# A change to a kernel

A Trainium2 kernel in Tile. Each change is traced through the code before it is run; then its result is given, and at the end why.

## The inputs

From the reference program:

~~~python
D_MODEL = 1024
BATCH = 1
SEQ = 256
DEPTH = 2
GRID_W = 64
CTX_LEN = 256
N_HEADS_A = 4
HEAD_DIM_A = 64
V_DIM_A = 2 * HEAD_DIM_A
ATTN_WIDTH = N_HEADS_A * V_DIM_A
SSM_WIDTH = D_MODEL // 2
SSM_GROUP = 16
SSM_GROUPS = SSM_WIDTH // SSM_GROUP
SSM_STATE = 64
D_FF = 4 * D_MODEL
Q_COLS = N_HEADS_A * 2 * HEAD_DIM_A
K_COLS = N_HEADS_A * 2 * HEAD_DIM_A
V_COLS = ATTN_WIDTH
U_COLS = SSM_WIDTH
G_COLS = 2 * D_MODEL
IN_SPLITS = (Q_COLS, Q_COLS + K_COLS, Q_COLS + K_COLS + V_COLS, Q_COLS + K_COLS + V_COLS + U_COLS)
IN_COLS = Q_COLS + K_COLS + V_COLS + U_COLS + G_COLS
Q_BLOCK = 128
ROPE_BASE = 10000.0
ROPE_AXIS_DIM = HEAD_DIM_A // 2
N_FREQ = ROPE_AXIS_DIM // 2
NORM_EPS = 1e-6
kernel_name = "hybrid_diffattn_s5_dit_trunk"
_drawn_inputs = setup_inputs
def setup_inputs(seed: int = 0) -> dict:
    key = jax.random.key(seed)
    ks = iter(jax.random.split(key, 40))
    def nrm(shape, std):
        return jax.random.normal(next(ks), shape, jnp.float32) * std
    D, G, P, Hg = D_MODEL, SSM_GROUPS, SSM_STATE, SSM_GROUP
    log_lo, log_hi = math.log(1e-3), math.log(1e-1)
    return {
        "x": nrm((BATCH, SEQ, D), 1.0),
        "c": nrm((BATCH, D), 1.0),
        "ctx": nrm((BATCH, CTX_LEN, D), 1.0),
        "c_ctx": nrm((D,), 1.0),
        "ada_w": nrm((DEPTH, D, 6 * D), 0.5 * D ** -0.5),
        "ada_b": nrm((DEPTH, 6 * D), 0.02),
        "norm_g": 1.0 + nrm((DEPTH, 4, D), 0.02),
        "w_in": nrm((DEPTH, D, IN_COLS), D ** -0.5),
        "gate_b": nrm((DEPTH, G_COLS), 0.02),
        "lam_qk": nrm((DEPTH, 4, HEAD_DIM_A), 0.1),
        "subln_g": 1.0 + nrm((DEPTH, V_DIM_A), 0.02),
        "w_br_a": nrm((DEPTH, ATTN_WIDTH, D), ATTN_WIDTH ** -0.5),
        "ssm_a_re": -0.5 * jnp.exp(nrm((DEPTH, 2, G, P), 0.05)),
        "ssm_a_im": jnp.pi * jnp.arange(P, dtype=jnp.float32) + nrm((DEPTH, 2, G, P), 0.01),
        "ssm_b_re": nrm((DEPTH, 2, G, P, Hg), (2 * Hg) ** -0.5),
        "ssm_b_im": nrm((DEPTH, 2, G, P, Hg), (2 * Hg) ** -0.5),
        "ssm_c_re": nrm((DEPTH, 2, G, Hg, P), (2 * P) ** -0.5),
        "ssm_c_im": nrm((DEPTH, 2, G, Hg, P), (2 * P) ** -0.5),
        "ssm_log_dt": log_lo + (log_hi - log_lo) * jax.random.uniform(next(ks), (DEPTH, 2, G), jnp.float32),
        "ssm_d": nrm((DEPTH, SSM_WIDTH), 0.5),
        "w_glu": nrm((DEPTH, SSM_WIDTH, SSM_WIDTH), SSM_WIDTH ** -0.5),
        "b_glu": nrm((DEPTH, SSM_WIDTH), 0.02),
        "w_br_s": nrm((DEPTH, SSM_WIDTH, D), SSM_WIDTH ** -0.5),
        "w_out": nrm((DEPTH, D, D), D ** -0.5),
        "w_mlp1": nrm((DEPTH, D, D_FF), D ** -0.5),
        "b_mlp1": nrm((DEPTH, D_FF), 0.02),
        "w_mlp2": nrm((DEPTH, D_FF, D), D_FF ** -0.5),
        "b_mlp2": nrm((DEPTH, D), 0.02),
    }
def setup_inputs(seed=0):
    import zlib
    import numpy as np
    out = dict(_drawn_inputs(seed))
    spreads = {}
    factors = {'norm_g': 3.332,
     'gate_b': 8.0,
     'lam_qk': 3.576,
     'subln_g': 6.556,
     'ssm_a_re': 200.0,
     'ssm_a_im': 23.504,
     'ssm_b_re': 131.056,
     'ssm_b_im': 123.104,
     'ssm_c_re': 131.616,
     'ssm_c_im': 126.752,
     'ssm_log_dt': 81.392,
     'w_glu': 3.566,
     'b_glu': 45.636,
     'b_mlp1': 6.52,
     'b_mlp2': 29.528}
    for name, (base, spread) in spreads.items():
        noise = np.random.default_rng([zlib.crc32(name.encode()), seed]).standard_normal(out[name].shape)
        drawn = base * np.exp(spread * noise) if base else spread * noise
        out[name] = jnp.asarray(drawn.astype(out[name].dtype))
    for name, factor in factors.items():
        out[name] = (out[name] * factor).astype(out[name].dtype)
    return out
~~~

## The kernel

This version passes the check below. Parts that the changes do not touch are left out, as marked.

~~~python
import math
from contextlib import ExitStack
import numpy as np
import concourse.bass as bass
import concourse.tile as tile
from concourse import mybir
F32 = mybir.dt.float32
F32R = mybir.dt.float32r
BF = mybir.dt.bfloat16
I32 = mybir.dt.int32
AF = mybir.ActivationFunctionType
OP = mybir.AluOpType
AX = mybir.AxisListType
D = 1024
DEPTH = 2
GRID_W = 64
NTOK = 256
NH = 4
NG = 32
HG = 16
NSTATE = 64
T = 8
NCH = NTOK // T
EPS = 1e-6
NUNIT = 114
U_U, U_K, U_V, U_Q, U_GA, U_GLU, U_GS, U_OUT, U_MLP = 0, 4, 8, 12, 16, 28, 30, 42, 50
V_GATE, V_B1, V_BGLU, V_D, V_SUB, NVEC = 0, 16, 48, 52, 56, 57
MAGIC = 12582912.0
def trunk(tc, I, out):
    nc = tc.nc
    ctx = ExitStack()
    with ctx:
        P = lambda name, bufs, **k: ctx.enter_context(tc.tile_pool(name=name, bufs=bufs, **k))
        const = P("const", 1)
        act = P("act", 15)
        rawp = P("raw", 3)
        wp = P("w", 4)
        xp = P("xp", 3)
        mid = P("mid", 6)
        rowp = P("row", 3)
        small = P("small", 6)
        scn = P("scn", 2)
        perl = P("perl", 2)
        chk = P("chk", 1)
        dram = P("dram", 1, space=bass.MemoryType.DRAM)
        pa_ = P("pa", 4, space=bass.MemoryType.PSUM)
        pb_ = P("pb", 2, space=bass.MemoryType.PSUM)
        pc_ = P("pc", 2, space=bass.MemoryType.PSUM)
        V, A, G, PE, S = nc.vector, nc.scalar, nc.gpsimd, nc.tensor, nc.sync
        def shaped(t, shape):
            n = 1
            for s in shape:
                n *= s
            v = t[:, :n]
            if len(shape) == 1:
                return v
            names = "abcde"[:len(shape)]
            return v.rearrange("p (" + " ".join(names) + ") -> p " + " ".join(names),
                               **{c: s for c, s in zip(names, shape)})
        def slot(shape, dt=F32, name="a"):
            return shaped(act.tile([128, 2048], dt, name=name, tag="a"), shape)
        def m2(n=512, dt=F32, name="m"):
            return mid.tile([128, 512], dt, name=name, tag="m")[:, :n]
        def xtile(name="x"):
            return xp.tile([128, 1024], F32, name=name, tag="x")
        def bank(name="mm"):
            return pa_.tile([128, 512], F32, name=name, tag="mm")
        def bbank(name="bb"):
            return pb_.tile([128, 512], F32, name=name, tag="bb")
        def tbank(name="tr"):
            return pc_.tile([128, 512], F32, name=name, tag="tr")
        def f(ap):
            return ap.bitcast(F32)
        def split(hi, lo, src):
            A.activation(hi, src, AF.Copy)
            V.tensor_tensor(lo, src, f(hi), op=OP.subtract)
        def mm3(ps, sh, sl, mh, ml, first, last):
            PE.matmul(ps, sh, mh, start=first, stop=False)
            PE.matmul(ps, sh, ml, start=False, stop=False)
            PE.matmul(ps, sl, mh, start=False, stop=last)
        order = []
        for L in range(DEPTH):
            order += [(L, i) for i in range(U_U, U_V)] + [(L, i) for i in range(U_Q, U_GA)]
            order += [(L, i) for i in range(U_V, U_Q)]
# ... lines 85 to 94 left out
                if g < 7:
                    seq += [U_MLP + 8 * g + 8 + 2 + i for i in range(2)]
            order[mo:] = [(L, i) for i in seq]
        ready = {}
        pos = [0]
        def prefetch(n):
            while pos[0] < len(order) and len(ready) < n:
                L, i = order[pos[0]]
                pos[0] += 1
                raw = rawp.tile([128, 1024], F32, name="raw", tag="raw")
                S.dma_start(out=raw, in_=I["wts"][L, i])
                hi = wp.tile([128, 1024], F32R, name="whi", tag="whi")
                lo = wp.tile([128, 1024], F32R, name="wlo", tag="wlo")
                split(hi, lo, raw)
                ready[L, i] = (hi, lo)
        def unit(L, i, ahead=2):
            prefetch(1)
            assert (L, i) in ready, ((L, i), list(ready))
            u = ready.pop((L, i))
            prefetch(ahead)
            return u
        def uview(u, a):
            return [t.rearrange("p (a c) -> p a c", a=a) for t in u]
        cc = const.tile([128, 8, 2], F32, name="cc")
        S.dma_start(out=cc, in_=I["cc"])
        ident = const.tile([128, 128], F32, name="ident")
        rope = const.tile([128, 2, 256], F32, name="rope")
        vecs = [perl.tile([128, NVEC], F32, name="vec") for L in range(DEPTH)]
        junk = const.tile([128, 512], BF, name="junk")
        def sumsq(src, ss):
            A.activation(junk[:, :src.shape[-1]], src, AF.Square, accum_out=ss)
        def rsq(v, n):
            R = small.tile([128, 6, 4], F32, name="rsq")
# ... lines 128 to 131 left out
            for i in range(3):
                if n == 1:
                    V.tensor_scalar(t, h, y, y, op0=OP.mult, op1=OP.mult)
                else:
                    V.tensor_tensor(t, y, y, op=OP.mult)
                    V.tensor_tensor(t, t, h, op=OP.mult)
# ... lines 138 to 141 left out
        def rms2(srcs):
            ss = small.tile([128, 4], F32, name="ss", tag="ss")
            sumsq(srcs[0], ss[:, 0:1])
            V.tensor_scalar(ss[:, 2:3], ss[:, 0:1], 1.0 / D, EPS, op0=OP.mult, op1=OP.add)
            sumsq(srcs[1], ss[:, 1:2])
            V.scalar_tensor_tensor(ss[:, 3:4], ss[:, 1:2], 1.0 / D, ss[:, 2:3], op0=OP.mult, op1=OP.add)
            return rsq(ss[:, 3:4], 1)
        cs = const.tile([128, 8, 32], F32, name="cs")
        V.memset(cs, 0.0)
        th = small.tile([128, 8, 2], F32, name="thc")
        A.activation(th, cc, AF.Tanh, scale=0.5)
        V.tensor_scalar(th, th, 0.5, 0.5, op0=OP.mult, op1=OP.add)
        V.tensor_tensor(cs[:, :, 0:2], cc, th, op=OP.mult)
        mods, rows = {}, {}
        def ada_gen(L, g):
            ps = bank("ada")
            for k in range(8):
                for jp in range(2):
                    raw = rawp.tile([128, 1024], F32, name="raw", tag="raw")
                    S.dma_start(out=raw, in_=I["ada_w"][L, k * 128:(k + 1) * 128,
                                                       g * 2048 + jp * 1024:g * 2048 + (jp + 1) * 1024])
                    for jj in range(2):
                        j = 2 * jp + jj
                        PE.matmul(ps[32 * j:32 * j + 32, :], cs[:, k, :], raw[:, jj * 512:(jj + 1) * 512],
                                  start=(k == 0), stop=(k == 7))
                yield
            ab = m2(name="ab")
            gr = m2(name="gr")
            S.dma_start(out=ab, in_=I["adab"][L, :, g])
            S.dma_start(out=gr, in_=I["grow"][L, :, g])
            R = rowp.tile([128, 512], F32, name="row", tag="row")
            V.tensor_tensor(R, ps, ab, op=OP.add)
            lo, hi = slice(0, 64), slice(64, 128)
            if g == 0:
                V.scalar_tensor_tensor(R[hi], R[hi], 1.0, gr[hi], op0=OP.add, op1=OP.mult)
            elif g == 1:
                V.tensor_tensor(R[lo], R[lo], gr[lo], op=OP.mult)
            else:
                V.scalar_tensor_tensor(R[lo], R[lo], 1.0, gr[lo], op0=OP.add, op1=OP.mult)
                V.tensor_tensor(R[hi], R[hi], gr[hi], op=OP.mult)
            pt = tbank("modt")
            for cb in range(4):
                PE.transpose(pt[:, cb * 128:(cb + 1) * 128], R[:, cb * 128:(cb + 1) * 128], ident)
            mt = perl.tile([128, 4, 4, 2], F32, name=f"mod{g}")
            V.tensor_copy(mt, pt.rearrange("p (cb j w) -> p j cb w", cb=4, j=4)[:, :, :, 0:2])
            mods[L, g] = mt.rearrange("p j cb v -> p (j cb) v")
            rows[L, g] = R
            yield
        def gate_rep(L, which, vs):
            R, j0 = (rows[L, 1], 0) if which == 0 else (rows[L, 2], 2)
            gg = slot([2, 1024], name="gg")
            for v in vs:
                for j in range(2):
                    ps = tbank("ggp")
                    r = 32 * (j0 + j) + v
                    PE.matmul(ps, ident[:, r:r + 1].to_broadcast([128, 128]), R, start=True, stop=True)
                    A.activation(gg[:, v, j * 512:(j + 1) * 512], ps, AF.Copy)
            return gg
        ssmt = {}
        def vt(n, eng, o, a, b, op):
            eng.tensor_tensor(o, a, b, op=op)
        def ssm_params(L):
            tb = slot([2048], name="sq")
            q = tb[:, 0:960].rearrange("p (n g) -> p n g", g=32)
            S.dma_start(out=q[:, 0:3], in_=I["sa"][L])
            cnt = [3]
            def new():
                cnt[0] += 1
                return q[:, cnt[0] - 1]
            def ts(o, a, s1, s2, o0, o1):
                V.tensor_scalar(o, a, s1, s2, op0=o0, op1=o1)
            def stt(o, a, s, b, o0, o1):
                V.scalar_tensor_tensor(o, a, s, b, op0=o0, op1=o1)
            def tt(o, a, b, op):
                V.tensor_tensor(o, a, b, op=op)
            MU, AD, SU = OP.mult, OP.add, OP.subtract
# ... lines 218 to 220 left out
            def exp_(x, e, em1):
# ... lines 222 to 231 left out
                stt(e, t3, 1.0, s, AD, MU)
                if em1 is not None:
                    tt(t4, t3, s, MU)
                    ts(em1, s, -1.0, None, AD, OP.bypass)
# ... lines 236 to 244 left out
            c1 = 6.28125
            c2 = float(np.round((2 * math.pi - c1) * 2 ** 21) / 2 ** 21)
            c3 = 2 * math.pi - c1 - c2
            ts(t0, phi, 1.0 / (2 * math.pi), MAGIC, MU, AD)
# ... lines 249 to 274 left out
            ts(Lr[:, 1], lm, 1.0, None, AD, OP.bypass)
            den, wr, wi = new(), new(), new()
            tt(t0, re, re, MU)
            tt(t1, im, im, MU)
# ... lines 279 to 282 left out
            tt(t0, t0, t1, AD)
            tt(wr, t0, den, MU)
            tt(t0, Li[:, 1], re, MU)
            tt(t1, lm, im, MU)
            tt(t0, t0, t1, SU)
            tt(wi, t0, den, MU)
            for n in (1, 2, 4):
                w = q[:, 22:22 + n]
                w2 = q[:, 26:26 + n]
                br = Lr[:, n:n + 1].to_broadcast([128, n, 32])
                bi = Li[:, n:n + 1].to_broadcast([128, n, 32])
                xr, xi = Lr[:, 1:1 + n], Li[:, 1:1 + n]
                yr, yi = Lr[:, n + 1:2 * n + 1], Li[:, n + 1:2 * n + 1]
                tt(w, xr, br, MU)
                tt(w2, xi, bi, MU)
                tt(yr, w, w2, SU)
                tt(w, xr, bi, MU)
                tt(w2, xi, br, MU)
                tt(yi, w, w2, AD)
            pcs = slot([640], name="pc")
            pc = pcs[:, 0:512].rearrange("p (r k g) -> p r k g", r=2, k=8)
            pw_ = pcs[:, 512:640].rearrange("p (n g) -> p n g", n=4)
            for r, LL in ((0, Lr), (1, Li)):
                V.tensor_copy(pc[0:64, r], LL[0:64, 0:8])
                V.tensor_copy(pc[64:128, r], LL[64:128, 0:8][:, ::-1])
            ar = perl.tile([128, 2, 2, 32], F32, name="ar")
            V.tensor_copy(ar[:, 0], Lr[:, 8:9].to_broadcast([128, 2, 32]))
            V.tensor_copy(ar[:, 1, 0], Li[:, 8])
            V.tensor_scalar(ar[:, 1, 1], Li[:, 8], -1.0, None, op0=MU)
            for n, src in enumerate((wr, wi, Lr[:, 1], Li[:, 1])):
                V.tensor_copy(pw_[:, n], src)
            ssmt[L] = dict(pc=pc, ar=ar, wr=pw_[:, 0], wi=pw_[:, 1], lr=pw_[:, 2], li=pw_[:, 3])
            ssmt[L]["et"] = [dram.tile([128, 8, 2, 128], F32, name=f"et{L}_{c}") for c in range(4)]
            ssmt[L]["cl"] = [dram.tile([128, 8, 2, 128], F32, name=f"cl{L}_{c}") for c in range(4)]
            ssmt[L]["kd"] = dram.tile([16, 32, 240], F32, name=f"kd{L}")
            yield
        def cmul(o, pr, pi, br, bi, n, engs, sign, shape):
            t = xtile("cm").rearrange("p (g s h) -> p g s h", g=shape[0], s=shape[1])
            e1, e2 = engs
            e1.tensor_tensor(o, pr, br, op=OP.mult)
            e2.tensor_tensor(t, pi, bi, op=OP.mult)
            e1.tensor_tensor(o, o, t, op=sign)
        def ssm_chunk(L, c):
            z = ssmt[L]
            g8 = slice(8 * c, 8 * c + 8)
            bc = chk.tile([128, 2, 8, 16], F32, name="bch")
            cch = chk.tile([128, 2, 8, 16], F32, name="cch")
            S.dma_start(out=bc, in_=I["sb"][L, :, :, g8])
            S.dma_start(out=cch, in_=I["sc"][L, :, :, g8])
            b2 = chk.tile([128, 2, 9, 16], F32, name="b2")
            b3 = chk.tile([128, 2, 8, 16], F32, name="b3")
            V.memset(b2[:, :, 8], 0.0)
            sh = [128, 8, 16]
            def bcast(a):
                return a[:, g8][:, :, None].to_broadcast(sh)
            t = m2(128, name="t").rearrange("p (g h) -> p g h", g=8)
            wr, wi, lr, li = (bcast(z[n]) for n in ("wr", "wi", "lr", "li"))
            br, bi = b2[:, 0, 0:8], b2[:, 1, 0:8]
            V.tensor_tensor(br, bc[:, 0], wr, op=OP.mult)
            V.tensor_tensor(t, bc[:, 1], wi, op=OP.mult)
            V.tensor_tensor(br, br, t, op=OP.subtract)
            V.tensor_tensor(bi, bc[:, 1], wr, op=OP.mult)
            V.tensor_tensor(t, bc[:, 0], wi, op=OP.mult)
            V.scalar_tensor_tensor(bi, bi, -1.0, t, op0=OP.mult, op1=OP.subtract)
            V.tensor_tensor(b3[:, 0], br, lr, op=OP.mult)
            V.tensor_tensor(t, bi, li, op=OP.mult)
            V.tensor_tensor(b3[:, 0], b3[:, 0], t, op=OP.add)
            V.tensor_tensor(b3[:, 1], bi, lr, op=OP.mult)
            V.tensor_tensor(t, br, li, op=OP.mult)
            V.tensor_tensor(b3[:, 1], b3[:, 1], t, op=OP.subtract)
            E = slot([2, 8, 128], name="E")
            pcg = z["pc"][:, :, :, g8]
            full = [128, 8, 8, 16]
            def pw(r, rev):
                a = pcg[:, r]
                if rev:
                    a = a[:, ::-1]
                return a.rearrange("p s g -> p g s")[:, :, :, None].to_broadcast(full)
            def hb(a):
                return a[:, :, None, :].to_broadcast(full)
            Ev = E.rearrange("p r g (s h) -> p r g s h", s=8)
            cmul(Ev[:, 0], pw(0, True), pw(1, True), hb(b3[:, 0]), hb(b3[:, 1]), 0, (V, V), OP.add, (8, 8))
            cmul(Ev[:, 1], pw(0, True), pw(1, True), hb(b3[:, 1]), hb(b3[:, 0]), 0, (G, V), OP.subtract, (8, 8))
            yield
            C = slot([8, 2, 128], name="CL")
            Cv = C.rearrange("p g r (s h) -> p g r s h", s=8)
            cmul(Cv[:, :, 0], pw(0, False), pw(1, False), hb(cch[:, 0]), hb(cch[:, 1]), 0, (V, V), OP.subtract, (8, 8))
            cmul(Cv[:, :, 1], pw(0, False), pw(1, False), hb(cch[:, 1]), hb(cch[:, 0]), 0, (G, V), OP.add, (8, 8))
            S.dma_start(out=z["cl"][c], in_=C)
            yield
            ET = slot([8, 2, 128], name="ET")
            for gp in range(4):
                pt = tbank("ett")
                for gi in range(2):
                    for r in range(2):
                        o = (gi * 2 + r) * 128
                        PE.transpose(pt[:, o:o + 128], E[:, r, 2 * gp + gi, :], ident)
                A.activation(ET[:, 2 * gp:2 * gp + 2].rearrange("p g r s -> p (g r s)"), pt, AF.Copy)
            S.dma_start(out=z["et"][c], in_=ET)
# ... lines 382 to 390 left out
                        PE.matmul(o, b2f[ro, r, gi * 16:gi * 16 + 32], C[ro, gi, r, :],
                                  start=(r == 0), stop=(r == 1), tile_position=(64 * d, 32 * j))
            kt = m2(480, name="kt").rearrange("p (g n) -> p g n", g=2)
            pf, pb_ = (p[:, 0:256].rearrange("p (g n) -> p g n", g=2) for p in pks)
            V.tensor_copy(kt[:, :, 0:128], pb_)
            V.tensor_tensor(kt[:, :, 112:128], kt[:, :, 112:128], pf[:, :, 0:16], op=OP.add)
            V.tensor_copy(kt[:, :, 128:240], pf[:, :, 16:128])
            for j in range(4):
                S.dma_start(out=z["kd"][:, 8 * c + j:8 * c + j + 5:4], in_=kt[32 * j:32 * j + 16])
            yield
        def hstore(nt, name):
            per = 2048 // nt
            tl = [slot([per, nt], F32R, name=name) for _ in range(8 // per)]
            def get(k, n=1):
                t = tl[k // per]
                return t[:, k % per:k % per + n] if n > 1 else t[:, k % per]
            return get
        def norm_r(xt):
            return rms2([xt[:, 0:512], xt[:, 512:1024]])
        def norm_h(xt, r, v, modA, modS, hh, hl, col):
            for q in range(2):
                xn = m2(name="xn")
                V.tensor_scalar(xn, xt[:, q * 512:(q + 1) * 512], r, None, op0=OP.mult)
                pt = tbank("ht")
                for j in range(4):
                    PE.transpose(pt[:, j * 128:(j + 1) * 128], xn[:, j * 128:(j + 1) * 128], ident)
                hf = m2(name="hf")
                for j in range(4):
                    k = 4 * q + j
                    sl = slice(j * 128, (j + 1) * 128)
                    if j % 2:
                        A.activation(hf[:, sl], pt[:, sl], AF.Identity, scale=modA[:, k, v:v + 1],
                                     bias=modS[:, k, v:v + 1])
                    else:
                        V.tensor_scalar(hf[:, sl], pt[:, sl], modA[:, k, v:v + 1], modS[:, k, v:v + 1],
                                        op0=OP.mult, op1=OP.add)
                hf3 = hf.rearrange("p (j t) -> p j t", j=4)
                split(hh(4 * q, 4)[:, :, col:col + 128], hl(4 * q, 4)[:, :, col:col + 128], hf3)
        def resid(src, xt, gg, v, eng):
            r = rms2(src)
            for hf in range(2):
                sl = slice(hf * 512, (hf + 1) * 512)
                t = m2(name="rt")
                eng[hf].tensor_tensor(t, src[hf], gg[:, v, sl], op=OP.mult)
                V.scalar_tensor_tensor(xt[:, sl], t, r, xt[:, sl], op0=OP.mult, op1=OP.add)
        bgq = []
        def pump(n=1):
            for _ in range(n):
                while bgq:
                    try:
                        next(bgq[0])
                        break
                    except StopIteration:
                        bgq.pop(0)
                else:
                    return
        def run(g):
            for _ in g:
                pass
        def step(g, n):
            for _ in range(n):
                if next(g, "end") == "end":
                    return
        ag = ada_gen(0, 0)
        xs = [I["x"][t * 128:(t + 1) * 128] for t in range(4)]
        step(ag, 3)
        S.dma_start(out=ident, in_=I["ident"])
        par = ssm_params(0)
        step(par, 1)
        xt = []
        for t in range(4):
            step(ag, 1)
        S.dma_start(out=rope, in_=I["rope"])
        for L in range(DEPTH):
            S.dma_start(out=vecs[L], in_=I["vec"][L])
        run(par)
        run(ag)
        hh, hl = hstore(512, "hh"), hstore(512, "hl")
        for t in range(4):
            x = xtile()
            S.dma_start(out=x, in_=xs[t])
            r = norm_r(x)
            norm_h(x, r, 1 if t < 2 else 0, mods[0, 0][:, 8:16], mods[0, 0][:, 0:8], hh, hl, t * 128)
        prefetch(2)
        for c in range(3):
            run(ssm_chunk(0, c))
        for L in range(DEPTH):
            last = L == DEPTH - 1
            li = 0.8 - 0.6 * math.exp(-0.3 * L)
            vec = vecs[L]
            z = ssmt[L]
            tiles = [2, 3] if last else [0, 1, 2, 3]
            ntl = len(tiles)
            nt = 256 if last else 512
            t0 = tiles[0]
            lc0 = 256 if last else 0
            if last:
                hh, hl = hh1, hl1
            hv = perl.tile([128, 21], F32, name="hv")
            V.tensor_scalar(hv[:, 0:16], vec[:, V_GATE:V_GATE + 16], 0.5, None, op0=OP.mult)
            V.tensor_scalar(hv[:, 16:20], vec[:, V_BGLU:V_BGLU + 4], 0.5, None, op0=OP.mult)
            V.tensor_scalar(hv[:, 20:21], vec[:, V_SUB:V_SUB + 1], 1.0 - li, None, op0=OP.mult)
            lq = m2(256, name="lamqk")
            S.dma_start(out=lq, in_=I["lamqk"][L:L + 1].to_broadcast([128, 256]))
            lq = lq.rearrange("p (a d) -> p a d", a=4)
            ls = small.tile([128, 4], F32, name="ls", tag="ss")
# ... lines 497 to 499 left out
            A.activation(ls[:, 0:2], ls[:, 0:2], AF.Exp)
            V.tensor_tensor(ls[:, 2:3], ls[:, 1:2], ls[:, 0:1], op=OP.subtract)
            nlam = perl.tile([128, 1], F32, name="nlam")
            V.tensor_scalar(nlam, ls[:, 2:3], -li, None, op0=OP.add)
            def proj(u, mh, ml, c0, n, kn=8, b=0, name="pj", ps=None, bk=bank, o0=0):
                if ps is None:
                    ps = bk(name)
                wh, wl = uview(u, 8)
                for k in range(kn):
                    mm3(ps[:, o0:o0 + n], wh[:, b * kn + k], wl[:, b * kn + k], mh(k)[:, c0:c0 + n],
                        ml(k)[:, c0:c0 + n], k == 0, k == kn - 1)
                return ps
            def halves(units, mh, ml, name):
                us = [unit(L, i, 4 - len(units)) for i in units]
                pss = [bank(name) for _ in units]
                for c0 in (0, 256):
                    for u, ps in zip(us, pss):
                        proj(u, mh, ml, c0, 256, ps=ps, o0=c0)
                return pss
            if L == 0:
                bgq.append(ssm_chunk(0, 3))
                bgq.append(ada_gen(0, 1))
                bgq.append(ada_gen(0, 2))
            uT = slot([4, 512], name="uT")
            ud = dram.tile([512, 512], F32, name=f"ud{L}")
            pss = halves([U_U + b for b in range(4)], hh, hl, "u")
            for b in range(4):
                A.activation(uT[:, b].rearrange("p (s e c) -> p e s c", s=8, e=2),
                             pss[b].rearrange("p (e s c) -> p e s c", e=2, s=8), AF.Copy)
                A.dma_start(out=ud[b * 128:(b + 1) * 128], in_=uT[:, b])
            U = slot([32, 64], name="U")
            udv = ud.rearrange("(g h) (s c) -> s h g c", h=16, s=8)
            for s in range(8):
                (A if s % 2 else S).dma_start(out=U[16 * s:16 * s + 16], in_=udv[s])
            def rope_(dst, ps, n, scale):
                A.activation(dst, ps[:, :n], AF.Copy, scale=scale)
                lt = dst[:, n - 256:n]
                sh = m2(256, name="sh")
                V.stream_shuffle(sh, lt, [(i + 16) % 32 for i in range(32)])
                G.tensor_tensor(sh, sh, rope[:, 1], op=OP.mult)
                V.tensor_tensor(lt, lt, rope[:, 0], op=OP.mult)
                V.tensor_tensor(lt, lt, sh, op=OP.add)
            kT = slot([4, 512], name="kT")
            for b in range(4):
                ps = proj(unit(L, U_K + b), hh, hl, 0, 512, name="k")
                rope_(kT[:, b], ps, 512, 1.0)
                pump(2)
            Vt = [slot([32, 2, 32], name="Vt") for _ in range(2)]
            Ur = U.rearrange("p g (e c) -> p g e c", e=2)[:, :, :, ::-1]
            def vgen():
                for c in range(4):
                    ET = slot([8, 2, 128], name="ETl")
                    S.dma_start(out=ET, in_=z["et"][c])
                    for g4 in range(2):
                        ps = bbank("V")
                        pv = ps.rearrange("p (g r i) -> p g r i", g=4, r=2)
                        for gi in range(4):
                            g = 8 * c + 4 * g4 + gi
                            for r in range(2):
                                e = ET[:, 4 * g4 + gi, r]
                                PE.matmul(pv[0:64, gi, r], e[:, 0:64], U[:, g], start=True, stop=True)
                                PE.matmul(pv[64:128, gi, r], e[:, 64:128], Ur[:, g], start=True, stop=True)
                        gs = slice(8 * c + 4 * g4, 8 * c + 4 * g4 + 4)
                        for e in range(2):
                            A.activation(Vt[e][:, :, :, gs].rearrange("p i r g -> p g r i"),
                                         pv[:, :, :, 32 * e:32 * e + 32], AF.Copy)
                        yield
            vg = vgen()
            qT = slot([4, nt], name="qT")
            for b in range(4):
                ps = proj(unit(L, U_Q + b), hh, hl, lc0, nt, name="q")
                rope_(qT[:, b], ps, nt, 0.125)
                step(vg, 2)
                pump()
            def scan():
                for i in range(1, 63):
                    cur, prev = Vt[i // 32][:, i % 32], Vt[(i - 1) // 32][:, (i - 1) % 32]
                    s1 = scn.tile([128, 2, 32], F32, name="s1")
                    s2 = scn.tile([128, 2, 32], F32, name="s2")
                    V.tensor_tensor(s1, prev, z["ar"][:, 0], op=OP.mult)
                    V.tensor_tensor(s2, prev[:, ::-1], z["ar"][:, 1], op=OP.mult)
                    V.tensor_tensor(cur, cur, s1, op=OP.add)
                    V.tensor_tensor(cur, cur, s2, op=OP.add)
                    yield
            vb = [bank("v") for _ in range(4)]
            Vk = slot([4, 512], name="Vk")
            sc = scan()
            for uu in range(4):
                wh, wl = uview(unit(L, U_V + uu), 2)
                for kk in range(2):
                    k = 2 * uu + kk
                    for t in range(4):
                        c = slice(t * 128, t * 128 + 128)
                        mm3(vb[t], hh(k)[:, c], hl(k)[:, c], wh[:, kk], wl[:, kk], k == 0, k == 7)
                step(sc, 10)
                pump()
            for t in range(4):
                A.activation(Vk[:, t], vb[t], AF.Copy)
            def segtiles():
                if not last:
                    yield 0, 256
                    yield 1, 256
                yield 2, 512
                yield 3, 512
            oh, ol = slot([4, nt], F32R, name="oh"), slot([4, nt], F32R, name="ol")
            def att1(t, nk, h):
                qc = (t - t0) * 128
                mx = small.tile([128, 2], F32, name="mx", tag="mx")
                lsum = small.tile([128, 2], F32, name="lsum", tag="lsum")
# ... lines 609 to 622 left out
            def att2(t, nk, h, p, po):
                pt = tbank("pdt")
                nkt = nk // 128
                for j in range(nkt):
                    PE.transpose(pt[:, j * 128:(j + 1) * 128], p[:, j * 128:(j + 1) * 128], ident)
                pd = m2(nk, name="pdT")
                A.activation(pd, pt[:, :nk], AF.Copy)
                for j in range(nkt):
                    PE.matmul(po[:, h * 128:(h + 1) * 128], pd[:, j * 128:(j + 1) * 128],
                              Vk[:, j, h * 128:(h + 1) * 128], start=(j == 0), stop=(j == nkt - 1))
            def att3(t, po):
                qc = (t - t0) * 128
                ss = small.tile([128, 4], F32, name="sso", tag="ss")
# ... lines 636 to 669 left out
            def m1(k):
                return m1s[k // per][:, k % per]
# ... lines 672 to 681 left out
            A_ = 2 if not last else 4
            ncol = 128 // A_
            S2 = [slot([16, 2, ncol], name="S2") for _ in range(2)]
            for gh in range(2):
# ... lines 686 to 688 left out
                F_, B_ = slice(0, 64), slice(64, 128)
# ... lines 690 to 701 left out
            def ygen():
                Ms, CLs = {}, {}
                for b in range(8 // A_):
                    ps = bbank("y")
                    for a in range(A_):
                        for gi in range(4):
                            g = b * 4 * A_ + 4 * a + gi
                            if g % 16 == 0:
                                M = slot([16, 128], name="M")
# ... lines 711 to 715 left out
                            if g % 8 == 0:
                                CL = slot([8, 2, 128], name="CLl")
# ... lines 718 to 729 left out
            N = nt
# ... lines 731 to 754 left out
            def pa_unit(fp):
                u = unit(L, U_GA + 3 * fp)
                for b in range(2):
                    k = 2 * fp + b
                    pa = proj(u, lambda j: oh[:, j], lambda j: ol[:, j], 0, nt, kn=4, b=b, name="pa")
                    V.scalar_tensor_tensor(m1(k), m1(k), 1.0, pa[:, :nt], op0=OP.add, op1=OP.mult)
# ... lines 761 to 782 left out
            def yview(t, j):
                if last:
                    return t[:, j]
                return t[:, j].rearrange("p (s e c) -> p e s c", s=8, e=2)
# ... lines 787 to 817 left out
            xd = dram.tile([512, 1024], F32, name=f"xm{L}")
# ... lines 819 to 835 left out
                def later(c):
                    yield from ssm_chunk(L + 1, c)
# ... lines 838 to 840 left out
            def acc(ti, half):
                return accs[ti // 2][:, ti % 2, half * 512:(half + 1) * 512]
# ... lines 843 to 845 left out
            def act2(fb, ps):
                if fb % 2 == 0:
                    hid[fb // 2] = slot([2, 2, nt], F32R, name="hid")
                zz = m2(nt, name="zz")
                V.tensor_scalar(zz, ps[:, :nt], vec[:, V_B1 + fb:V_B1 + fb + 1], 0.0, op0=OP.add, op1=OP.max)
                hi, lo = hid[fb // 2][:, fb % 2, 0], hid[fb // 2][:, fb % 2, 1]
                A.activation(hi, zz, AF.Square)
                G.tensor_tensor(zz, zz, zz, op=OP.mult)
                V.tensor_tensor(lo, zz, f(hi), op=OP.subtract)
                pump()
            def mlp1(fb):
                act2(fb, proj(unit(L, U_MLP + 8 * (fb // 4) + fb % 4), h2, l2, 0, nt, name="m1p", bk=bbank))
            NGRP = 8
# ... lines 859 to 864 left out
            for grp in range(NGRP):
# ... lines 866 to 868 left out
                def hk(k, hl_, c):
                    return hid[(4 * grp + k) // 2][:, k % 2, hl_, c]
# ... lines 871 to 888 left out
                else:
# ... lines 890 to 895 left out
                    if not last:
                        hh1, hl1 = hstore(512, "hh"), hstore(512, "hl")
                        xd = dram.tile([512, 1024], F32, name=f"xe{L}")
# ... lines 899 to 917 left out
def _blocks_a(w, cols):
    k = w.shape[0] // 128
    return w[:, cols].reshape(k, 128, -1, 128).transpose(2, 1, 0, 3)
def _blocks_b(w, n):
    k = w.shape[0] // 128
    return w.reshape(k // 2, 2, 128, n, 512).transpose(3, 0, 2, 1, 4)
def layout(x, c, ctx, c_ctx, ada_w, ada_b, norm_g, w_in, gate_b, lam_qk, subln_g, w_br_a,
           ssm_a_re, ssm_a_im, ssm_b_re, ssm_b_im, ssm_c_re, ssm_c_im, ssm_log_dt, ssm_d,
           w_glu, b_glu, w_br_s, w_out, w_mlp1, b_mlp1, w_mlp2, b_mlp2):
    r = {}
    perm = lambda a: a.reshape(NCH, T, D).transpose(1, 0, 2).reshape(NTOK, D)
    r["x"] = np.concatenate([perm(ctx[0]), perm(x[0])], 0)
    r["cc"] = np.stack([c[0], c_ctx], -1).reshape(8, 128, 2).transpose(1, 0, 2)
    r["ada_w"] = ada_w
    ab = ada_b.reshape(DEPTH, 3, 4, 512).transpose(0, 2, 1, 3)
    r["adab"] = np.repeat(ab, 32, axis=1)
    g = norm_g.reshape(DEPTH, 4, 2, 512)
    gr = np.stack([np.concatenate([g[:, 0], g[:, 0]], 1), np.concatenate([g[:, 1], g[:, 1]], 1),
                   np.concatenate([g[:, 2], g[:, 3]], 1)], 2)
    r["grow"] = np.repeat(gr, 32, axis=1)
    un = []
    for L in range(DEPTH):
        A = lambda w, lo, hi: _blocks_a(w, slice(lo, hi)).reshape(-1, 128, 1024)
        def A4(w):
            b = _blocks_a(w, slice(0, w.shape[1]))
            return b.reshape(-1, 2, 128, 512).transpose(0, 2, 1, 3).reshape(-1, 128, 1024)
        wi = w_in[L]
        parts = [A(wi, 1536, 2048), A(wi, 512, 1024), _blocks_b(wi[:, 1024:1536], 1).reshape(-1, 128, 1024),
                 A(wi, 0, 512)]
        ga, gs = A(wi, 2048, 3072), A(wi, 3072, 4096)
        bra, brs = A4(w_br_a[L]), A4(w_br_s[L])
        for fp in range(4):
            parts += [bra[fp:fp + 1], ga[2 * fp:2 * fp + 2]]
        parts.append(A4(w_glu[L]))
        for fp in range(4):
            parts += [brs[fp:fp + 1], gs[2 * fp:2 * fp + 2]]
        parts.append(_blocks_b(w_out[L], 2).reshape(-1, 128, 1024))
        m1 = A(w_mlp1[L], 0, 4096)
        m2 = _blocks_b(w_mlp2[L], 2).reshape(2, 8, 2, 128, 1024)
        for gp in range(8):
            parts += [m1[4 * gp:4 * gp + 4], m2[:, gp].reshape(4, 128, 1024)]
        un.append(np.concatenate(parts, 0))
    r["wts"] = np.stack(un)
    assert r["wts"].shape[1] == NUNIT
    fm = lambda a: a.reshape(DEPTH, -1, 128).transpose(0, 2, 1)
    r["vec"] = np.concatenate([fm(gate_b), fm(b_mlp1), fm(b_glu), fm(ssm_d), fm(subln_g)], 2)
    r["b2"] = b_mlp2
    r["lamqk"] = lam_qk.reshape(DEPTH, 256)
    dp = lambda a: a.transpose(0, 1, 3, 2).reshape(DEPTH, 128, NG)
    ld = np.repeat(ssm_log_dt[:, :, None, :], NSTATE, axis=2).reshape(DEPTH, 128, NG)
    r["sa"] = np.stack([dp(ssm_a_re), dp(ssm_a_im), ld], 2)
    bb = lambda a: a.transpose(0, 1, 3, 2, 4).reshape(DEPTH, 128, NG, HG)
    cb = lambda a: a.transpose(0, 1, 4, 2, 3).reshape(DEPTH, 128, NG, HG)
    r["sb"] = np.stack([bb(ssm_b_re), bb(ssm_b_im)], 2)
    r["sc"] = np.stack([cb(ssm_c_re), cb(ssm_c_im)], 2)
    nf = 16
    inv = (np.float32(10000.0) ** (-np.arange(nf, dtype=np.float32) / np.float32(nf))).astype(np.float32)
    tok = np.arange(NTOK).reshape(NCH, T).T.reshape(-1)
    ang = np.stack([(tok // GRID_W).astype(np.float32)[:, None] * inv,
                    (tok % GRID_W).astype(np.float32)[:, None] * inv], 0)
    cos, sin = np.cos(ang).transpose(0, 2, 1), np.sin(ang).transpose(0, 2, 1)
    co = np.concatenate([cos, cos], 1).reshape(64, NTOK)
    si = np.concatenate([-sin, sin], 1).reshape(64, NTOK)
    r["rope"] = np.stack([np.concatenate([co, co]), np.concatenate([si, si])], 1)
    r["ident"] = np.eye(128, dtype=np.float32)
    return {k: np.ascontiguousarray(v, dtype=np.float32) for k, v in r.items()}
def build(arrays):
    import concourse.bacc as bacc
    nc = bacc.Bacc("TRN2", target_bir_lowering=False, num_devices=1)
    I = {k: nc.dram_tensor("in_" + k, v.shape, mybir.dt.from_np(v.dtype), kind="ExternalInput").ap()
         for k, v in arrays.items()}
    out = nc.dram_tensor("out_0", (NTOK, D), F32, kind="ExternalOutput").ap()
    with tile.TileContext(nc) as tc:
        trunk(tc, I, out)
    return nc
def kernel(**inputs):
    from concourse.bass_utils import run_bass_kernel_spmd
    arrays = layout(**{k: np.asarray(v) for k, v in inputs.items()})
    nc = build(arrays)
    r = run_bass_kernel_spmd(nc, [{"in_" + k: v for k, v in arrays.items()}], core_ids=[0])
    o = r.results[0]["out_0"]
    return np.ascontiguousarray(o.reshape(T, NCH, D).transpose(1, 0, 2).reshape(1, NTOK, D))
~~~

## The check

Each version is built for the chip and then run in the instruction-level simulator with its race detector on. The run must end, and the outputs must be finite and agree with the reference within bounds. A version can fail by a data race, a semaphore race, a deadlock, NaN or inf, wrong values, a read of memory that it has not written, or a refusal by the build. The simulator fills memory that was never written with NaN and refuses most reads of bytes that still belong to an earlier tile. Tile gives a tile its slot at its first write; tiles of one tag take their slots in the order in which the code first writes them, while other ready work may be reordered; a deadlock over slots is found when the kernel is built.

## Change 1, to the kernel above

~~~diff
--- before.py
+++ after.py
@@ -26,6 +26,7 @@
 U_U, U_K, U_V, U_Q, U_GA, U_GLU, U_GS, U_OUT, U_MLP = 0, 4, 8, 12, 16, 28, 30, 42, 50
 V_GATE, V_B1, V_BGLU, V_D, V_SUB, NVEC = 0, 16, 48, 52, 56, 57
 MAGIC = 12582912.0
+HP = 100
 def trunk(tc, I, out):
     nc = tc.nc
     ctx = ExitStack()
@@ -41,7 +42,7 @@
         small = P("small", 6)
         scn = P("scn", 2)
         perl = P("perl", 2)
-        chk = P("chk", 1)
+        chk = P("chk", 2)
         dram = P("dram", 1, space=bass.MemoryType.DRAM)
         pa_ = P("pa", 4, space=bass.MemoryType.PSUM)
         pb_ = P("pb", 2, space=bass.MemoryType.PSUM)
@@ -101,11 +102,12 @@
             while pos[0] < len(order) and len(ready) < n:
                 L, i = order[pos[0]]
                 pos[0] += 1
-                raw = rawp.tile([128, 1024], F32, name="raw", tag="raw")
-                S.dma_start(out=raw, in_=I["wts"][L, i])
-                hi = wp.tile([128, 1024], F32R, name="whi", tag="whi")
-                lo = wp.tile([128, 1024], F32R, name="wlo", tag="wlo")
-                split(hi, lo, raw)
+                with tc.high_priority(offset=HP):
+                    raw = rawp.tile([128, 1024], F32, name="raw", tag="raw")
+                    S.dma_start(out=raw, in_=I["wts"][L, i])
+                    hi = wp.tile([128, 1024], F32R, name="whi", tag="whi")
+                    lo = wp.tile([128, 1024], F32R, name="wlo", tag="wlo")
+                    split(hi, lo, raw)
                 ready[L, i] = (hi, lo)
         def unit(L, i, ahead=2):
             prefetch(1)
@@ -156,10 +158,17 @@
         def ada_gen(L, g):
             ps = bank("ada")
             for k in range(8):
+                first = L == 0 and g == 0
+                if first:
+                    full = slot([2048], name="adaw")
+                    S.dma_start(out=full, in_=I["ada_w"][L, k * 128:(k + 1) * 128, 0:2048])
                 for jp in range(2):
-                    raw = rawp.tile([128, 1024], F32, name="raw", tag="raw")
-                    S.dma_start(out=raw, in_=I["ada_w"][L, k * 128:(k + 1) * 128,
-                                                       g * 2048 + jp * 1024:g * 2048 + (jp + 1) * 1024])
+                    if first:
+                        raw = full[:, jp * 1024:(jp + 1) * 1024]
+                    else:
+                        raw = rawp.tile([128, 1024], F32, name="raw", tag="raw")
+                        S.dma_start(out=raw, in_=I["ada_w"][L, k * 128:(k + 1) * 128,
+                                                           g * 2048 + jp * 1024:g * 2048 + (jp + 1) * 1024])
                     for jj in range(2):
                         j = 2 * jp + jj
                         PE.matmul(ps[32 * j:32 * j + 32, :], cs[:, k, :], raw[:, jj * 512:(jj + 1) * 512],
@@ -204,6 +213,8 @@
             tb = slot([2048], name="sq")
             q = tb[:, 0:960].rearrange("p (n g) -> p n g", g=32)
             S.dma_start(out=q[:, 0:3], in_=I["sa"][L])
+            bcs = slot([4, 32, 16], name="bc")
+            S.dma_start(out=bcs, in_=I["sbc"][L])
             cnt = [3]
             def new():
                 cnt[0] += 1
@@ -311,24 +322,21 @@
             V.tensor_scalar(ar[:, 1, 1], Li[:, 8], -1.0, None, op0=MU)
             for n, src in enumerate((wr, wi, Lr[:, 1], Li[:, 1])):
                 V.tensor_copy(pw_[:, n], src)
-            ssmt[L] = dict(pc=pc, ar=ar, wr=pw_[:, 0], wi=pw_[:, 1], lr=pw_[:, 2], li=pw_[:, 3])
+            ssmt[L] = dict(bc=bcs, pc=pc, ar=ar, wr=pw_[:, 0], wi=pw_[:, 1], lr=pw_[:, 2], li=pw_[:, 3])
             ssmt[L]["et"] = [dram.tile([128, 8, 2, 128], F32, name=f"et{L}_{c}") for c in range(4)]
             ssmt[L]["cl"] = [dram.tile([128, 8, 2, 128], F32, name=f"cl{L}_{c}") for c in range(4)]
             ssmt[L]["kd"] = dram.tile([16, 32, 240], F32, name=f"kd{L}")
             yield
         def cmul(o, pr, pi, br, bi, n, engs, sign, shape):
             t = xtile("cm").rearrange("p (g s h) -> p g s h", g=shape[0], s=shape[1])
-            e1, e2 = engs
+            e1, e2, e3 = engs
             e1.tensor_tensor(o, pr, br, op=OP.mult)
             e2.tensor_tensor(t, pi, bi, op=OP.mult)
-            e1.tensor_tensor(o, o, t, op=sign)
+            e3.tensor_tensor(o, o, t, op=sign)
         def ssm_chunk(L, c):
             z = ssmt[L]
             g8 = slice(8 * c, 8 * c + 8)
-            bc = chk.tile([128, 2, 8, 16], F32, name="bch")
-            cch = chk.tile([128, 2, 8, 16], F32, name="cch")
-            S.dma_start(out=bc, in_=I["sb"][L, :, :, g8])
-            S.dma_start(out=cch, in_=I["sc"][L, :, :, g8])
+            bc, cch = z["bc"][:, 0:2, g8], z["bc"][:, 2:4, g8]
             b2 = chk.tile([128, 2, 9, 16], F32, name="b2")
             b3 = chk.tile([128, 2, 8, 16], F32, name="b3")
             V.memset(b2[:, :, 8], 0.0)
@@ -361,13 +369,13 @@
             def hb(a):
                 return a[:, :, None, :].to_broadcast(full)
             Ev = E.rearrange("p r g (s h) -> p r g s h", s=8)
-            cmul(Ev[:, 0], pw(0, True), pw(1, True), hb(b3[:, 0]), hb(b3[:, 1]), 0, (V, V), OP.add, (8, 8))
-            cmul(Ev[:, 1], pw(0, True), pw(1, True), hb(b3[:, 1]), hb(b3[:, 0]), 0, (G, V), OP.subtract, (8, 8))
+            cmul(Ev[:, 0], pw(0, True), pw(1, True), hb(b3[:, 0]), hb(b3[:, 1]), 0, (V, G, V), OP.add, (8, 8))
+            cmul(Ev[:, 1], pw(0, True), pw(1, True), hb(b3[:, 1]), hb(b3[:, 0]), 0, (G, V, G), OP.subtract, (8, 8))
             yield
             C = slot([8, 2, 128], name="CL")
             Cv = C.rearrange("p g r (s h) -> p g r s h", s=8)
-            cmul(Cv[:, :, 0], pw(0, False), pw(1, False), hb(cch[:, 0]), hb(cch[:, 1]), 0, (V, V), OP.subtract, (8, 8))
-            cmul(Cv[:, :, 1], pw(0, False), pw(1, False), hb(cch[:, 1]), hb(cch[:, 0]), 0, (G, V), OP.add, (8, 8))
+            cmul(Cv[:, :, 0], pw(0, False), pw(1, False), hb(cch[:, 0]), hb(cch[:, 1]), 0, (V, G, V), OP.subtract, (8, 8))
+            cmul(Cv[:, :, 1], pw(0, False), pw(1, False), hb(cch[:, 1]), hb(cch[:, 0]), 0, (G, V, G), OP.add, (8, 8))
             S.dma_start(out=z["cl"][c], in_=C)
             yield
             ET = slot([8, 2, 128], name="ET")
@@ -397,6 +405,7 @@
             V.tensor_copy(kt[:, :, 128:240], pf[:, :, 16:128])
             for j in range(4):
                 S.dma_start(out=z["kd"][:, 8 * c + j:8 * c + j + 5:4], in_=kt[32 * j:32 * j + 16])
+            z["done", c] = True
             yield
         def hstore(nt, name):
             per = 2048 // nt
@@ -451,29 +460,29 @@
             for _ in range(n):
                 if next(g, "end") == "end":
                     return
-        ag = ada_gen(0, 0)
         xs = [I["x"][t * 128:(t + 1) * 128] for t in range(4)]
-        step(ag, 3)
-        S.dma_start(out=ident, in_=I["ident"])
         par = ssm_params(0)
         step(par, 1)
-        xt = []
+        ag = ada_gen(0, 0)
+        step(ag, 2)
+        S.dma_start(out=ident, in_=I["ident"])
+        xt, xr = [], []
         for t in range(4):
+            x = slot([1024], name="x0")
+            S.dma_start(out=x, in_=xs[t])
+            xt.append(x)
             step(ag, 1)
-        S.dma_start(out=rope, in_=I["rope"])
-        for L in range(DEPTH):
-            S.dma_start(out=vecs[L], in_=I["vec"][L])
         run(par)
+        for t in range(4):
+            xr.append(norm_r(xt[t]))
         run(ag)
         hh, hl = hstore(512, "hh"), hstore(512, "hl")
         for t in range(4):
-            x = xtile()
-            S.dma_start(out=x, in_=xs[t])
-            r = norm_r(x)
-            norm_h(x, r, 1 if t < 2 else 0, mods[0, 0][:, 8:16], mods[0, 0][:, 0:8], hh, hl, t * 128)
-        prefetch(2)
-        for c in range(3):
-            run(ssm_chunk(0, c))
+            norm_h(xt[t], xr[t], 1 if t < 2 else 0, mods[0, 0][:, 8:16], mods[0, 0][:, 0:8], hh, hl, t * 128)
+            prefetch(1 + t)
+        for L in range(DEPTH):
+            S.dma_start(out=vecs[L], in_=I["vec"][L])
+        S.dma_start(out=rope, in_=I["rope"])
         for L in range(DEPTH):
             last = L == DEPTH - 1
             li = 0.8 - 0.6 * math.exp(-0.3 * L)
@@ -517,7 +526,9 @@
                         proj(u, mh, ml, c0, 256, ps=ps, o0=c0)
                 return pss
             if L == 0:
-                bgq.append(ssm_chunk(0, 3))
+                for c in range(4):
+                    bgq.append(ssm_chunk(0, c))
+                pump(2)
                 bgq.append(ada_gen(0, 1))
                 bgq.append(ada_gen(0, 2))
             uT = slot([4, 512], name="uT")
@@ -548,6 +559,8 @@
             Ur = U.rearrange("p g (e c) -> p g e c", e=2)[:, :, :, ::-1]
             def vgen():
                 for c in range(4):
+                    while ("done", c) not in z:
+                        pump()
                     ET = slot([8, 2, 128], name="ETl")
                     S.dma_start(out=ET, in_=z["et"][c])
                     for g4 in range(2):
@@ -968,8 +981,7 @@
     r["sa"] = np.stack([dp(ssm_a_re), dp(ssm_a_im), ld], 2)
     bb = lambda a: a.transpose(0, 1, 3, 2, 4).reshape(DEPTH, 128, NG, HG)
     cb = lambda a: a.transpose(0, 1, 4, 2, 3).reshape(DEPTH, 128, NG, HG)
-    r["sb"] = np.stack([bb(ssm_b_re), bb(ssm_b_im)], 2)
-    r["sc"] = np.stack([cb(ssm_c_re), cb(ssm_c_im)], 2)
+    r["sbc"] = np.stack([bb(ssm_b_re), bb(ssm_b_im), cb(ssm_c_re), cb(ssm_c_im)], 2)
     nf = 16
     inv = (np.float32(10000.0) ** (-np.arange(nf, dtype=np.float32) / np.float32(nf))).astype(np.float32)
     tok = np.arange(NTOK).reshape(NCH, T).T.reshape(-1)
~~~

### Trace

1. Hunks in order.
 - `HP = 100`, used by `tc.high_priority` around `prefetch` (tags raw, whi, wlo).
 - `chk` goes from 1 to 2 buffers; `bch` and `cch` leave it.
 - `ada_gen(0, 0)` loads each k block as one `slot([2048])` (tag a) in place of two raw tiles.
 - `ssm_params` gains `bcs = slot([4, 32, 16])`, loaded from `I["sbc"][L]` and kept as `z["bc"]`.
 - `cmul` takes three engines; G now runs one product in the `(V, G, V)` calls, and one product and the combine in the `(G, V, G)` calls.
 - `ssm_chunk` sets `z["done", c]`.
 - The prologue is reordered: x goes to four `slot([1024])`, norms come early, `prefetch(1 + t)`.
 - All four chunks of layer 0 go to `bgq`; `vgen` pumps until its chunk is done.
 - `layout` replaces `sb` and `sc` by `sbc`.

2. Does `sbc` carry the right data? `bb` and `cb` each give (2, 128, 32, 16). Stacking four on axis 2 gives (2, 128, 4, 32, 16), and `[L]` gives [128, 4, 32, 16], which is `bcs`: 2048 floats, exactly one slot. `z["bc"][:, 0:2, g8]` is (b_re, b_im) as [128, 2, 8, 16], and `2:4` is (c_re, c_im). `bc[:, 0]` is [128, 8, 16] against `bcast(...)` of the same shape. `build` makes its inputs from `arrays`, so the name exists. The printed readers of `sb` and `sc` are both gone.

3. Are the G operands legal? In `cmul` with `(V, G, V)`, G reads `pi` (`pc`, SBUF), `b3` or `cch` (SBUF) and writes an xp tile. With `(G, V, G)` it reads and writes `o`, in slot E or C, all SBUF. GPSIMD cannot access PSUM (Trainium skill, PSUM page), and none of these operands is there. The patterns match those G already took as `e1`: partition plus three free dims. The V and G handoffs on `o` and `t` go through tile accesses, so Tile makes the waits.

4. The ada view: for g = 0 the columns 0:2048 are one load. `raw = full[:, jp * 1024:...]` then `raw[:, jj * 512:...]` covers j = 0..3, as before. The start flag at k == 0 and stop at k == 7 are untouched. `cs` is written before `ag` starts. `ident` is loaded before its first printed reader, the transpose in the last `ada_gen` step.

5. Prologue slots (15 of tag a). In order: sq, bc, adaw0, adaw1, x0, adaw2, x1, adaw3, x2, adaw4, x3, adaw5 make 12; pc makes 13; adaw6 and adaw7 make 15. Part of `ssm_params` is left out, and it may take more. Do the four `hstore` tiles then wait on something later? Each adaw dies with its four matmuls, which need only `cs` and the ada bank, so slots come back without help from later tiles. The hh and hl tiles wait only on those.
 The four `xr` views hold four of the rsq tag's six buffers; `norm_h` takes none.

6. Prefetch: `prefetch(1 + t)` for t = 0..3 leaves four units ready, filling the four whi and four wlo buffers. `halves` pops U0..U3 with `ahead` = 0, and each `prefetch(1)` finds a nonempty `ready`, except none is needed after the fourth. K0 is then fetched by `unit`, and its whi waits for U0 to be used, which is earlier code. High priority may issue these sooner, but tiles of one tag keep code order, and Tile orders accesses by dependence.

7. Does `vgen` ever read an unwritten `et`, or pump for ever? In layer 0 the chunks stand first in `bgq`. `z["done", c]` is set after the `et`, `cl` and `kd` stores of that chunk, and only then is `ET` loaded. In layer 1 the flag comes from `later`, which runs the same `ssm_chunk`; its queueing is partly left out. The old code also had to trace those stores before reading them, so an empty queue with a missing flag would mean an old read of unwritten DRAM. The deferred generator is never re-entered: `vgen` is not in `bgq`.

8. Slots in layer 0, in code order. Base: bc, pc, hh 2, hl 2 = 6. `pump(2)` adds E and C (8), then uT (9), U (10). In the K loop: kT, ET, giving at most 12 with uT still held. In the Q loop: 6 + uT, U, kT, qT, Vt 2 = 12.
 With three yields per chunk, ten pumps have run by then: chunks 0..2 are done and chunk 3 has E. With ETl, E and C the total is 15. `step(vg, 2)` finishes both `g4`, so ETl is dead when the following pump writes the chunk's ET: again 15. With a fourth yield in the left-out lines, `vgen`'s pumping happens before the next ETl, and the count is the same. After chunk 3, bc and pc have no readers; Vk, oh and ol fit.

9. The PSUM banks of `pa_` are the sharper question. With three yields, pump 13 in the Q loop starts `ada_gen(0, 1)`, whose `ps` stays open over the V loop (pumps 15 to 18 give k = 2..5). `vb` wants four banks of the four. Does v3 hang? v0..v2 take three, and v3 waits. V0's whi stays held by v3's matmuls, but V0..V3 need exactly four whi buffers, so v0 can run all eight k.
 Raw buffers: V3's raw follows the k = 2 ada raws, which free after matmuls into the already held `ps`. So v0 completes, `A.activation(Vk[:, 0], vb[0])` releases its bank, and v3 starts. GA0's whi waits for V0, and nothing before it needs GA0. No cycle closes, given that ready matmuls may pass v3's.

10. Later pumps: about 12 steps of the two ada generators remain after the V loop, against about 6 before. They must end before `mods[0, 1]`, `mods[0, 2]` and the rows are read. Attention and the drain are left out, so this cannot be counted. In the MLP of layer 0, h2/l2 (4), accs (2), hid (perhaps 4), E, C, ET, pc and the new bc make 15 at most by the printed lines. That fits, though exactly.

11. Space, in bytes per partition: act 122880, raw 12288, w 32768, xp 12288, mid 12288, row 6144 = 198656. With scn 1024 and const 4672 it is 204352. The printed perl tiles, padded, add about 2560: 206912. chk was 4224 and is (1152 + 1024) × 2 = 4352: 211264. The printed small tags add about 1536: 212800. The skill's SBUF page gives about 208 KiB usable, 212992. It only just fits in this count; the growth is 128. Left-out tiles could matter, but none is seen.

12. Weighing. Shapes, names, engines and first writes all close. The riskiest new access is the bank held by `ada_gen(0, 1)` across `vb`, closed by `A.activation(Vk[:, t], vb[t], AF.Copy)` freeing v0 with only four units needed. The residual risks are a slot cycle in the left-out MLP code and the tight space. The forecast is a pass.

Verdict before the run: it passes the check (chance of passing: 71 in 100).

### Result

The version passed the check.

## Why change 1 passed

A near version produced NaN or inf:

~~~text
NonfiniteError: et0_3_271 has 262144 nan elements, 100%
~~~

From that version to this one:

~~~diff
--- before.py
+++ after.py
@@ -27,4 +27,5 @@
 V_GATE, V_B1, V_BGLU, V_D, V_SUB, NVEC = 0, 16, 48, 52, 56, 57
 MAGIC = 12582912.0
+HP = 100
 def trunk(tc, I, out):
     nc = tc.nc
@@ -102,9 +103,10 @@
                 L, i = order[pos[0]]
                 pos[0] += 1
-                raw = rawp.tile([128, 1024], F32, name="raw", tag="raw")
-                S.dma_start(out=raw, in_=I["wts"][L, i])
-                hi = wp.tile([128, 1024], F32R, name="whi", tag="whi")
-                lo = wp.tile([128, 1024], F32R, name="wlo", tag="wlo")
-                split(hi, lo, raw)
+                with tc.high_priority(offset=HP):
+                    raw = rawp.tile([128, 1024], F32, name="raw", tag="raw")
+                    S.dma_start(out=raw, in_=I["wts"][L, i])
+                    hi = wp.tile([128, 1024], F32R, name="whi", tag="whi")
+                    lo = wp.tile([128, 1024], F32R, name="wlo", tag="wlo")
+                    split(hi, lo, raw)
                 ready[L, i] = (hi, lo)
         def unit(L, i, ahead=2):
@@ -404,4 +406,5 @@
             for j in range(4):
                 S.dma_start(out=z["kd"][:, 8 * c + j:8 * c + j + 5:4], in_=kt[32 * j:32 * j + 16])
+            z["done", c] = True
             yield
         def hstore(nt, name):
@@ -557,4 +560,6 @@
             def vgen():
                 for c in range(4):
+                    while ("done", c) not in z:
+                        pump()
                     ET = slot([8, 2, 128], name="ETl")
                     S.dma_start(out=ET, in_=z["et"][c])
~~~

The version holds because `vgen` does not trace the load of a chunk until that chunk has been traced: `while ("done", c) not in z: pump()`, with the flag set after `S.dma_start(out=z["et"][c], in_=ET)`. The code decides this: a DRAM load traced before its only store has no earlier writer to depend on.

The near version lacks the flag and the loop. It also lacks the `tc.high_priority` block, which does not change the order in which the chunk's store and load are traced. Its message names `et0_3_271`, layer 0, chunk 3; 262144 = 128·8·2·128, so every element was NaN. Before the last `step(vg, 2)`, 2 + 8 + 3 = 13 pumps have run. With three yields per chunk, chunk 3's store would be traced by pump 12, and nothing would be missing. Likely `ssm_chunk` has a fourth yield in its left-out lines: chunks 0 to 2 then take 12 pumps, and pump 13 traces only chunk 3's E work. The load comes before the store, and NaN follows.

On that count the loop here makes pumps 14, 15 and 16; the store and the flag are then traced before the load. The kernel before the change was protected by running three chunks in the prologue and queueing chunk 3 alone.

On a chip. No chip run of this version is shown, and a pass in the simulator leaves that open.

The trace in hindsight. Step 7 decided it: the flag follows the stores, "and only then is `ET` loaded".

The three-yield count of steps 8 and 9 was a guess over left-out lines, and the near message speaks against it. Step 8: "chunks 0..2 are done and chunk 3 has E"; with four yields, ten pumps finish chunks 0 and 1 and reach C of chunk 2. Step 8 did allow for a fourth yield, and its total of 15 slots still holds. Step 9: "pump 13 in the Q loop starts `ada_gen(0, 1)`"; with four yields it is pump 17, so the V loop's pumps 18 to 21 give k = 1..4, not "k = 2..5", and V3's raw follows the k = 1 raws. The bank is still held. The remaining ada steps of step 10 are then 13, not "about 12".

The pass settles the doubts on space, slots and the later ada steps in steps 5, 10 and 11 for this build.

To carry over. When prologue work becomes a generator pumped by count, count its yields against the pumps run before each reader is traced, or find the line that makes the reader pump until the store has been traced.
